# A change to a kernel

A Trainium2 kernel in Tile. Each change is traced through the code before it is run; then its result is given, and at the end why.

## The inputs

From the reference program:

~~~python
D_MODEL = 1024
BATCH = 1
SEQ = 2048
DEPTH = 1
EPS = 1e-6
NEG_INF = -1e30
A_HEADS = 8
A_HEAD_DIM = 64
A_WIDTH = A_HEADS * A_HEAD_DIM
DILATED_PATTERNS = ((128, 1), (512, 4), (2048, 16))
A_BLOCK = 64
REL_BUCKETS = 32
REL_MAX_DISTANCE = 1024
B_HEADS = 8
B_Q_LORA = 256
B_KV_LORA = 128
B_QK_NOPE = 64
B_QK_ROPE = 32
B_V_DIM = 64
B_WIDTH = B_HEADS * B_V_DIM
ROPE_THETA = 10000.0
B_Q_BLOCK = 128
MIX_WIDTH = A_WIDTH + B_WIDTH
IN_PROJ_WIDTH = 3 * A_WIDTH + B_Q_LORA + B_KV_LORA + B_QK_ROPE
N_GROUPS = 4
EXPERTS_PER_GROUP = 8
N_EXPERTS = N_GROUPS * EXPERTS_PER_GROUP
TOP_K_IN_GROUP = 2
EXPERT_FF = 256
MOE_BLOCK = 128
kernel_name = "hymba_dilated_mla_hmoe_encoder"
_drawn_inputs = setup_inputs
def setup_inputs(seed: int = 0) -> dict:
    key = jax.random.key(seed)
    ks = jax.random.split(key, 24)
    f32 = jnp.float32
    nrm = lambda k, shape, fan_in: jax.random.normal(k, shape, f32) * (fan_in ** -0.5)
    gain = lambda k, shape: 1.0 + 0.02 * jax.random.normal(k, shape, f32)
    return {
        "x": jax.random.normal(ks[0], (BATCH, SEQ, D_MODEL), f32),
        "g_attn_norm": gain(ks[1], (DEPTH, D_MODEL)),
        "w_in": nrm(ks[2], (DEPTH, D_MODEL, IN_PROJ_WIDTH), D_MODEL),
        "rel_bias": 0.5 * jax.random.normal(ks[3], (REL_BUCKETS, A_HEADS), f32),
        "g_q_latent": gain(ks[4], (DEPTH, B_Q_LORA)),
        "w_q_up": nrm(ks[5], (DEPTH, B_Q_LORA, B_HEADS * (B_QK_NOPE + B_QK_ROPE)), B_Q_LORA),
        "g_kv_latent": gain(ks[6], (DEPTH, B_KV_LORA)),
        "w_kv_up": nrm(ks[7], (DEPTH, B_KV_LORA, B_HEADS * (B_QK_NOPE + B_V_DIM)), B_KV_LORA),
        "g_out_a": gain(ks[8], (DEPTH, A_WIDTH)),
        "g_out_b": gain(ks[9], (DEPTH, B_WIDTH)),
        "w_out": nrm(ks[10], (DEPTH, MIX_WIDTH, D_MODEL), MIX_WIDTH),
        "g_ffn_norm": gain(ks[11], (DEPTH, D_MODEL)),
        "w_router_group": nrm(ks[12], (DEPTH, D_MODEL, N_GROUPS), D_MODEL),
        "b_router_group": 0.01 * jax.random.normal(ks[13], (DEPTH, N_GROUPS), f32),
        "w_router_expert": nrm(ks[14], (DEPTH, D_MODEL, N_EXPERTS), D_MODEL),
        "b_router_expert": 0.01 * jax.random.normal(ks[15], (DEPTH, N_EXPERTS), f32),
        "w_gate": nrm(ks[16], (DEPTH, N_EXPERTS, D_MODEL, EXPERT_FF), D_MODEL),
        "w_up": nrm(ks[17], (DEPTH, N_EXPERTS, D_MODEL, EXPERT_FF), D_MODEL),
        "w_down": nrm(ks[18], (DEPTH, N_EXPERTS, EXPERT_FF, D_MODEL), EXPERT_FF),
        "g_final": gain(ks[19], (D_MODEL,)),
    }
def setup_inputs(seed=0):
    import zlib
    import numpy as np
    out = dict(_drawn_inputs(seed))
    spreads = {}
    factors = {'g_q_latent': 3.161,
     'g_out_a': 3.303,
     'g_out_b': 3.027,
     'g_ffn_norm': 2.773,
     'b_router_group': 5.816,
     'b_router_expert': 6.113,
     'g_final': 2.838}
    for name, (base, spread) in spreads.items():
        noise = np.random.default_rng([zlib.crc32(name.encode()), seed]).standard_normal(out[name].shape)
        drawn = base * np.exp(spread * noise) if base else spread * noise
        out[name] = __import__('jax').numpy.asarray(drawn.astype(out[name].dtype))
    for name, factor in factors.items():
        out[name] = (out[name] * factor).astype(out[name].dtype)
    return out
~~~

## The kernel

This version passes the check below. Parts that the changes do not touch are left out, as marked.

~~~python
import math
from contextlib import ExitStack
from itertools import chain
import numpy as np
import concourse.bass as bass
import concourse.tile as tile
from concourse import mybir
from concourse.ap import dram_disjoint_views
from concourse.masks import make_identity
F32 = mybir.dt.float32
F32R = mybir.dt.float32r
F16 = mybir.dt.float16
BF16 = mybir.dt.bfloat16
I32 = mybir.dt.int32
AF = mybir.ActivationFunctionType
ALU = mybir.AluOpType
AX = mybir.AxisListType
PSUM = bass.MemoryType.PSUM
S, D = 2048, 1024
NT = 16
# ... lines 21 to 28 left out
class K:
    def __init__(self, tc, io, dram):
        self.tc, self.nc, self.io, self.dram = tc, tc.nc, io, dram
    def rsqrt(self, pool, out, ss, n, inv_n, name):
# ... lines 33 to 36 left out
        yi = y.bitcast(I32)
        nc.vector.tensor_single_scalar(t[:, 3].bitcast(I32), v.bitcast(I32), 1, op=ALU.logical_shift_right)
        nc.vector.tensor_scalar(yi, t[:, 3].bitcast(I32), -1.0, 1597463007.0, op0=ALU.mult, op1=ALU.add)
        nc.vector.tensor_scalar(v, v, -0.5, None, op0=ALU.mult)
        for it in range(3):
            dst = out if it == 2 else y
            if n == 1:
                nc.vector.tensor_scalar(a, y, y, v, op0=ALU.mult, op1=ALU.mult)
                nc.vector.tensor_scalar(dst, a, 1.5, y, op0=ALU.add, op1=ALU.mult)
            else:
                nc.vector.tensor_mul(a, y, y)
                nc.vector.tensor_mul(a, a, v)
                nc.vector.scalar_tensor_tensor(dst, a, 1.5, y, op0=ALU.add, op1=ALU.mult)
    def consts(self, ctx):
        nc, tc, io = self.nc, self.tc, self.io
        self.cp = ctx.enter_context(tc.tile_pool(name="consts", bufs=1))
        self.ident = self.cp.tile([128, 128], F32, name="ident")
        make_identity(nc, self.ident)
        self.css = self.cp.tile([128, 2, NT], F32, name="css")
        self.vbs = self.cp.tile([128, 2], F32, name="vb_scale")
        self.RF = self.cp.tile([128, 68], F32, name="rf")
        self.idx = self.cp.tile([128, E], I32, name="eidx")
        self.novf = self.cp.tile([128, 1], I32, name="novf")
        self.idx2 = self.cp.tile([128, 6], I32, name="eidx2")
        self.glat = self.cp.tile([128, 3], F32, name="glat")
        self.asc = self.cp.tile([128, 4, 2], F32, name="a_scale")
        self.mam = self.cp.tile([128, 6], F32, name="mla_norms")
# ... lines 64 to 66 left out
    def phase1(self):
        nc, tc, io, dr = self.nc, self.tc, self.io, self.dram
        x = io["x"][0].rearrange("(i c) d -> c i d", c=NT)
        w_in = io["w_in"][0].rearrange("(j p) n -> p j n", p=128)
        with ExitStack() as ctx:
            hp = ctx.enter_context(tc.tile_pool(name="hT", bufs=1))
            c3 = ExitStack()
# ... lines 74 to 86 stand in the diff
                for c0, w in cols:
                    nc.sync.dma_start(t.rearrange("p (j n) -> p j n", j=8)[:, :, n:n + w], w_in[:, :, c0:c0 + w])
                    n += w
                return t
            PASS = ((0, 0), (0, 1), (1, 0))
            wp = ctx.enter_context(tc.tile_pool(name="p1w", bufs=1))
            pt = ctx.enter_context(tc.tile_pool(name="p1pt", bufs=2, space=PSUM))
            pm = ctx.enter_context(tc.tile_pool(name="p1pm", bufs=4, space=PSUM))
            c1, c4 = ExitStack(), ExitStack()
            cev = c4.enter_context(tc.tile_pool(name="p1cev", bufs=2, side="right"))
            xp = c1.enter_context(tc.tile_pool(name="p1x", bufs=2))
            xts, xns = {}, {}
            def load_x(c):
                xts[c] = xp.tile([128, D], F32, name="x")
                nc.sync.dma_start(xts[c], x[c])
# ... lines 102 to 108 stand in the diff
            for h in range(2):
                r = rawp.tile([128, 2048], F32, name="raw")
                rv = r[:, :1664].rearrange("p (j n) -> p j n", j=4)
                nc.sync.dma_start(rv, w_in[:, 4 * h:4 * h + 4, 1536:1952])
                wraw.append(rv)
            load_x(1)
            nc.scalar.dma_start(rope, io["rope"])
            def norm_x(c):
                xn = xns[c] = xp.tile([128, D], F32, name="xn", bufs=3)
                ss = sm.tile([128, 2], F32, name="ss")
                nc.scalar.activation(xn, xts[c], AF.Square, accum_out=ss[:, 0:1])
                self.rsqrt(sm, ss[:, 1:2], ss[:, 0:1], 1, 1.0 / D, "rs")
                return ss[:, 1:2]
            def scale_x(c, rs):
                nc.vector.scalar_tensor_tensor(xns[c], xts[c], rs, gb, op0=ALU.mult, op1=ALU.mult)
                if c + 2 < NT:
                    load_x(c + 2)
            def stage_a(c):
                scale_x(c, norm_x(c))
            def stage_b(c):
                xn = xns.pop(c)
                for q in range(2):
                    ps = pt.tile([128, 4, 128], F32, name="pT")
# ... lines 132 to 139 stand in the diff
                for a, b in ((0, 0), (1, 0), (0, 1)):
                    for j in range(8):
                        nc.tensor.matmul(ps[:, :416], hT[a][:, j, c * 128:c * 128 + 128], wcv[b][:, j],
# ... lines 143 to 152 stand in the diff
                    nc.gpsimd.tensor_mul(t[:, i], u, v)
                nc.gpsimd.tensor_sub(x1, t[:, 0], t[:, 1])
# ... lines 155 to 165 stand in the diff
            stage_a(1)
            rs = norm_x(2)
            stage_c(0)
            stage_b(1)
            scale_x(2, rs)
            jobs = [("v", g) for g in range(2)] + [("qk", g) for g in range(4)]
            raws = {}
            ws = {}
            sps = {}
            def fetch(i):
                kind, g = jobs[i]
                raws[i] = load_raw([(1024 + 256 * g, 256)] if kind == "v" else
                                   [(128 * g, 128), (512 + 128 * g, 128)])
# ... lines 179 to 209 stand in the diff
                nc.vector.memset(am[:, 1:2], 0.0)
                jk = qkp.tile([128, 2048], BF16, name="qk_junk", bufs=1)
# ... lines 212 to 233 stand in the diff
                    next(vb, None)
                if c == 8:
                    fetch(0)
                    fetch(1)
                if c == NT - 1:
                    c1.close()
                    qkp = ctx.enter_context(tc.tile_pool(name="p1qk", bufs=2))
                    sps["pool"] = c3.enter_context(tc.tile_pool(name="p1split", bufs=1))
# ... lines 242 to 245 left out
            css2 = self.css.rearrange("p a c -> p (a c)")
            nc.vector.tensor_scalar(self.css[:, 0], self.css[:, 0], 0.5, None, op0=ALU.mult)
            self.rsqrt(sm, css2, css2, 2 * NT, 1.0 / 128, "rq")
            vts = [ev.tile([128, 4, VW], F16, name=f"v_sb{i}", bufs=1) for i in range(2)]
            for t in vts:
                nc.vector.memset(t, 1.0)
            for i, (kind, g) in enumerate(jobs):
                w = ws.pop(i)
                if i == 2:
                    vc = self.v_copies()
                if i == len(jobs) - 1:
                    c3.close()
# ... lines 258 to 265 stand in the diff
                if kind == "v":
                    for c in range(NT):
                        ps = pm.tile([128, 512], F32, name="pm")
                        n = 0
                        for a, b in PASS:
                            for j in range(8):
# ... lines 272 to 283 stand in the diff
                            vt.rearrange("p h n -> p (h n)"))
                else:
                    for hh in range(2):
                        for n4 in range(4):
                            ps = pm.tile([128, 512], F32, name="pm")
                            n = 0
                            for a, b in PASS:
                                for j in range(8):
                                    nc.tensor.matmul(ps, w[b][:, j, hh * 128:hh * 128 + 128],
                                                     hT[a][:, j, n4 * 512:n4 * 512 + 512],
                                                     start=(n == 0), stop=(n == 23))
# ... lines 295 to 303 stand in the diff
                            for t in range(2):
                                nc.sync.dma_start(dr["qk"][2 * g + hh, t, :, n4 * 512:n4 * 512 + 512], qs[t])
    def pow2_scale(self, sm, psp, am, k, scale, inv_dram=None, inv=None, low=1e-30):
        nc = self.nc
        m = sm.tile([128, 8], F32, name="p2")
        ps = psp.tile([128, 4, 128], F32, name="pT")
# ... lines 310 to 330 stand in the diff
        va, v1, v1e, v4, v4e = (dr[n] for n in ("va", "v1", "v1e", "v4", "v4e"))
        for c in range(0, 16, 4):
            nc.sync.dma_start(AP(v1, 8 * c * R, [[8 * R, 4], [128 * R, 15], [1, 8 * R]]),
                              AP(va, (128 * c + 4) * R, [[128 * R, 4], [8 * R, 15], [1, 8 * R]]))
            yield
# ... lines 336 to 349 left out
    def vb_scale(self, pool, psp, sm):
# ... lines 351 to 355 left out
        am = self.cp.tile([128, 4], F32, name="vbmax")
        nc.vector.memset(am[:, 1:2], 0.0)
        yield
        nc.scalar.activation(j.rearrange("p (h n) -> p h n", h=8), w.rearrange("p (h n) -> p h n", h=8)[:, :, 64:128],
                             AF.Square, accum_out=am[:, 0:1])
        nc.vector.tensor_reduce(am[:, 2:3], g, axis=AX.X, op=ALU.max, apply_absolute_value=True)
        yield
        yield from self.pow2_scale(sm, psp, am, 128.0, self.vbs[:, 0:1], None, self.vbs[:, 1:2])
    def bias_tables(self, pool, hi, psp):
        nc, io, dr = self.nc, self.io, self.dram
        a = pool.tile([128, 2048], F32, name="raw")
        b = pool.tile([128, 2048], F32, name="raw")
        cols = {"oh1": (0, 713), "oh4": (720, 672), "oh16": (1400, 256)}
        for n, (c, w) in cols.items():
            nc.sync.dma_start(a[:33, c:c + w], io[n])
        rb = a[:33, 1700:1708]
        nc.vector.memset(rb, -1e30)
        nc.sync.dma_start(a[:32, 1700:1708], io["rel_bias"])
        yield
        oh = [hi[:33, i] for i in range(3)]
        for o, (c, w) in zip(oh, cols.values()):
            nc.vector.tensor_copy(o[:, 0:w], a[:33, c:c + w])
        rbh, rbl = hi[:33, 3, 0:8], hi[:33, 3, 16:24]
        nc.vector.tensor_copy(rbh, rb)
        nc.vector.tensor_sub(rbl, rb, rbh)
        yield
        def table(src, n, dst):
            ps = psp.tile([128, 512], F32, name="pT")
            nc.tensor.matmul(ps[:8, :n], rbh, src, start=True, stop=False)
            nc.tensor.matmul(ps[:8, :n], rbl, src, start=False, stop=True)
            nc.vector.tensor_copy(dst, ps[:8, :n])
        o1 = oh[0][:, 0:736].rearrange("p (d j) -> p d j", j=23)
        for y in range(8):
            sl = b[:8, (y % 4) * 496:(y % 4) * 496 + 496]
            table(o1[:, 0:31, 7 - y:23 - y], 496, sl)
            nc.sync.dma_start(AP(dr["t1"], y * 496, [[8 * 496, 8], [1, 496]]), sl)
            if y % 2:
                yield
        v4 = b[:8, 0:672]
        for d0, d1 in ((0, 4), (4, 7)):
            table(oh[1][:, d0 * 96:d1 * 96], (d1 - d0) * 96, v4[:, d0 * 96:d1 * 96])
        for aa in range(4):
            src = v4[:, (3 - aa) * 96:(7 - aa) * 96]
            nc.sync.dma_start(AP(dr["r4"], aa * 3072, [[384, 8], [1, 384]]), src)
        yield
        v16 = b[:8, 992:1248]
        table(oh[2][:, 0:256], 256, v16)
        nc.sync.dma_start(AP(dr["r16"], 0, [[256, 8], [1, 256]]), v16)
# ... lines 404 to 414 left out
    def pre4(self, step):
        nc, io = self.nc, self.io
        f = lambda t: t[:, 0:1536].rearrange("p (k n) -> p k n", k=2)
        if step == 0:
            self.wq = [f(self.pre2.tile([128, S], F32R, name=n)) for n in ("wq_hi", "wq_lo")]
            self.wqraw = f(self.pre2.tile([128, S], F32, name="wq_raw"))
# ... lines 421 to 423 left out
        else:
            k = step - 1
            g = self.glat[:, k:k + 1]
            nc.scalar.activation(self.wq[1][:, k], self.wqraw[:, k], AF.Square, scale=g, accum_out=self.mam[:, k:k + 1])
            nc.scalar.activation(self.wq[0][:, k], self.wqraw[:, k], AF.Copy, scale=g)
            nc.vector.scalar_tensor_tensor(self.wq[1][:, k], self.wqraw[:, k], g, self.wq[0][:, k],
                                           op0=ALU.mult, op1=ALU.subtract)
    def pre_b(self, step):
# ... lines 432 to 435 left out
        else:
            t = self.pre.tile([128, 8, 256], F32, name="t1").rearrange("p h n -> p (h n)")
            self.cs = t[:, 0:512].rearrange("p (a t n) -> p a t n", a=2, t=NT)
            nc.sync.dma_start(self.cs, io["rope"])
            t = self.pre2.tile([128, S], F32, name="wq_raw")
# ... lines 441 to 443 left out
    def load_qk(self, h, pool):
        nc, dr = self.nc, self.dram
        QA = self.Qs[h, 16] = pool.tile([128, S], F16, name="QA16")
        for t in range(2):
            nc.sync.dma_start(QA[64 * t:64 * t + 64], dr["qk"][h, t, 0:64])
        self.Ks[h] = [pool.tile([128, S], F16, name=n) for n in ("KA", "KB")]
# ... lines 450 to 452 left out
    def phase3(self):
        nc, tc, io, dr = self.nc, self.tc, self.io, self.dram
        self.pre2 = self.c_pre.enter_context(tc.tile_pool(name="p3pre2", bufs=1, side="right"))
        with ExitStack() as ctx:
            q1 = ctx.enter_context(tc.tile_pool(name="p3q", bufs=1))
            wk = ctx.enter_context(tc.tile_pool(name="p3w", bufs=3))
# ... lines 459 to 464 left out
            Qs, Ks, vs = self.Qs, self.Ks, {}
            def perm_q(h, pat, r):
                if r == 0:
                    Qs[h, pat] = q1.tile([128, S], F16, name=f"QA{pat}", bufs=1)
                Q, src = Qs[h, pat], Qs[h, 16]
                if pat == 1:
                    nc.scalar.activation(Q.rearrange("p (t c y) -> p t c y", c=16, y=8)[:, 4 * r:4 * r + 4],
                                         src.rearrange("p (c t y) -> p t c y", c=16, y=8)[:, 4 * r:4 * r + 4], AF.Copy)
                else:
                    nc.scalar.activation(
                        Q.rearrange("p (r t a y) -> p r t a y", r=4, t=4, a=4)[:, r],
                        src.rearrange("p (a r t y) -> p r t a y", a=4, r=4, t=4)[:, r], AF.Copy)
            def load_v(p):
                R = 8 * VW
                t = vp.tile([128, 63, 2, VW], F16, name="v")
                f = t.rearrange("p b h n -> p b (h n)")
                def ld(np_, b0, nb, src):
                    nc.sync.dma_start(f[:np_, b0:b0 + nb], AP(src, p * 2 * VW, [[R, np_], [np_ * R, nb], [1, 2 * VW]]))
                vs[p] = t
# ... lines 484 to 507 left out
            next(vl)
            next(vl)
# ... lines 510 to 512 left out
            list(vl)
# ... lines 514 to 517 left out
            SLOT = {(pat, w): n for pat in (16, 4, 1) for n, w in enumerate(w for p, ws in units if p == pat for w in ws)}
# ... lines 519 to 557 left out
            def qk(s):
                h, pat, ws = seq[s]
                Q = Qs[h, pat]
                KA, KB = Ks[h]
                ps = psS.tile([128, 512], F32, name="S")
                o = 0
                for w in ws:
                    _, nx, na, _ = geom(pat, w)
# ... lines 566 to 570 left out
                state[s] = {"S": ps, "n": o}
            def soft1(s):
# ... lines 573 to 578 left out
                for w in ws:
                    x0, nx, na, nh = geom(pat, w)
                    n = na * nx
                    tb = tab[:, h]
                    out, in0 = sb[:, o:o + n], d["S"][:, o:o + n]
                    if nh == 1:
                        tb = tb[:, ::-1]
                    elif pat == 4:
                        tb = tb.rearrange("p (a x) -> p a x", a=na)[:, :, ::-1][:, :, x0:x0 + nx]
                    else:
                        tb = tb.rearrange("p (a x) -> p a x", a=na)[:, :, x0:x0 + nx]
                    if nh == 2:
                        out, in0 = (t.rearrange("p (a x) -> p a x", a=na) for t in (out, in0))
                    nc.vector.tensor_tensor_reduce(
                        out, in0, tb, scale=-1.0, scalar=1e38, op0=ALU.add, op1=ALU.min,
                        accum_out=res[:, SLOT[pat, w], 65:66])
                    o += n
                d["sb"] = sb
            def soft2(s):
# ... lines 598 to 603 left out
                _, nx, na, nh = geom(pat, ws[0])
# ... lines 605 to 610 left out
                for i in range(nw):
                    dst = pp[:, i * n:i * n + n].rearrange("p (h a x) -> p h a x", h=2, a=na)
                    src = sb[:, i * n:i * n + n].rearrange("p (a h x) -> p h a x", h=2, a=na)
                    nc.gpsimd.tensor_sub(dst, src, res[:, s0 + i, 65:66, None, None].to_broadcast([128, 2, na, nx // 2]))
            def soft3(s):
                pp, n = state[s]["P"], state[s]["n"]
                nc.scalar.activation(pp[:, 0:n], pp[:, 0:n], AF.Exp, scale=self.asc[:, seq[s][0] // 2, 1:2])
            def trans(s):
# ... lines 619 to 621 left out
                hi = wk.tile([128, 4, 128], F16, name="phi", bufs=4)
                lo = wk.tile([128, 4, 128], F16, name="plo", bufs=4)
# ... lines 624 to 633 left out
                for _, i, _, nk in blocks:
# ... lines 635 to 638 left out
                for b0, b1, nk in runs:
                    nc.scalar.activation(hi[:nk, b0:b1], ps[:nk, b0:b1], AF.Copy)
                d["T"] = (hi, lo, blocks, runs, ps)
            def low(s):
                hi, lo, _, runs, ps = state[s]["T"]
                for b0, b1, nk in runs:
                    nc.vector.tensor_sub(lo[:nk, b0:b1], ps[:nk, b0:b1], hi[:nk, b0:b1])
            def pv(s):
                h, pat, ws = seq[s]
                d = state.pop(s)
                hi, lo, blocks = d["T"][:3]
                vt = vs[h // 2]
                u = s % U
                g0, g1 = next(g for g in GROUPS if g[0] <= u < g[1])
# ... lines 653 to 657 left out
                for wi, w in enumerate(ws):
                    bl = [x for x in blocks if x[0] == w]
                    o = ps[:, w0 + wi]
                    for n, (_, b, vb, nk) in enumerate(bl):
                        last = n == len(bl) - 1
                        V = vt[:nk, vb, h % 2]
                        nc.tensor.matmul(o, hi[:nk, b], V[:, 0:65], start=(n == 0), stop=False)
                        nc.tensor.matmul(o[:, 0:64], hi[:nk, b], V[:, 65:129], start=False, stop=False)
                        nc.tensor.matmul(o, lo[:nk, b], V[:, 0:65], start=False, stop=last)
                if u == g1 - 1:
                    idx = SLOT[pat, units[g0][1][0]]
                    nc.scalar.activation(results(h, pat)[:, idx:idx + nw, 0:65], ps[:, :nw], AF.Copy)
# ... lines 670 to 672 left out
            for s in range(NS + 5):
                if s < NS:
# ... lines 675 to 687 left out
                    if u == 5 and h % 2 == 0 and h // 2 + 1 < 4:
                        list(load_v(h // 2 + 1))
# ... lines 690 to 701 left out
                if 0 <= s - 4 < NS:
                    low(s - 4)
                if 0 <= s - 5 < NS:
                    pv(s - 5)
# ... lines 706 to 708 left out
    def qk_scales(self, sm, psp):
        nc = self.nc
        V = nc.vector
        t = sm.tile([128, 16], F32, name="qks", bufs=1)
        ps = psp.tile([128, 4, 128], F32, name="pT")
        nc.tensor.matmul(ps[:, 0, 0:6], self.ones, self.mam, start=True, stop=True)
        V.tensor_copy(t[:, 0:6], ps[:, 0, 0:6])
        g = self.mam[:, 5:6]
# ... lines 717 to 723 left out
        V.tensor_scalar(t[:, 8:10], t[:, 6:8], 16.0, 1e30, op0=ALU.max, op1=ALU.min)
        ti = t.bitcast(I32)
        V.tensor_scalar(ti[:, 8:10], ti[:, 8:10], 1, None, op0=ALU.logical_shift_right)
        V.tensor_scalar(ti[:, 8:10], ti[:, 8:10], float(127 << 22), None, op0=ALU.add)
        V.tensor_single_scalar(ti[:, 10:12], ti[:, 8:10], 0x7F800000, op=ALU.bitwise_and)
        V.tensor_scalar(self.mls.bitcast(I32)[:, 0:2], ti[:, 10:12], -1.0, float((127 + 14 + 127) << 23),
                        op0=ALU.mult, op1=ALU.add)
        V.tensor_scalar(ti[:, 12:14], ti[:, 10:12], -float(14 << 23), None, op0=ALU.add)
# ... lines 732 to 734 left out
    def mla(self):
# ... lines 736 to 738 left out
        with ExitStack() as ctx:
            self.open5()
            pq = ctx.enter_context(tc.tile_pool(name="p4q", bufs=1))
            pp = ctx.enter_context(tc.tile_pool(name="p4", bufs=1))
            names = ("Kh", "Kl", "Qh", "Ql")
            half = [self.slot(i, F16) for i in range(2)]
            QK = [{n: half[i // 2][:, S * (i % 2):S * (i % 2) + S] for i, n in enumerate(names)},
                  {n: pq.tile([128, S], F16, name=n) for n in names}]
            sq, sk, es, l64 = (self.mls[:, i:i + 1] for i in range(4))
# ... lines 748 to 750 left out
            VB = pp.tile([128, NT, 8, VW], F16, name="VB")
            vsc, vinv = self.vbs[:, 0:1], self.vbs[:, 1:2]
            sm = self.sm4 = ctx.enter_context(tc.tile_pool(name="p4sm", bufs=2))
            with ExitStack() as c2:
                self.mla_prep(c2, PASS, VB, ckvT, wkv, QK, vsc)
            self.c_pre.close()
            wk = ctx.enter_context(tc.tile_pool(name="p4w", bufs=3))
# ... lines 758 to 768 left out
            def prep(h, i):
                d = QK[h % 2]
                n4 = i // 2
                sl = slice(512 * n4, 512 * n4 + 512)
                ps = psX.tile([128, 512], F32, name="X")
# ... lines 774 to 777 left out
                else:
                    for j in range(4):
                        nc.tensor.transpose(ps[0:96, 128 * j:128 * j + 128], qraw[h][:, 4 * n4 + j], self.ident)
                    self.put_q(d, ps, sl)
            def maxpass(m, i):
# ... lines 783 to 791 left out
                nc.vector.tensor_reduce(part[m][:, qt, kc:kc + 1], ps, axis=AX.X, op=ALU.max)
                if kc == 3:
                    nc.vector.tensor_reduce(mz[m % 2][:, qt, 96:97], part[m][:, qt], axis=AX.X, op=ALU.max)
            def mrow(m):
                h, n = divmod(m, 4)
                ps = psX.tile([128, 512], F32, name="X")
# ... lines 798 to 802 left out
            def scores(s, j):
# ... lines 804 to 807 left out
                if j == 0:
                    state[s] = (psS.tile([128, 2, 512], F32, name="S"),)
# ... lines 810 to 815 left out
                if j == 1:
                    hi = wk.tile([128, 2, 512], F16, name="hi", bufs=4)
                    p32 = wk.tile([128, 2, 512], F32, name="p32")
                    lo = wk.tile([128, 2, 512], F16, name="lo", bufs=4)
# ... lines 820 to 822 left out
            def lows(s):
                hi, lo, p32 = state[s]
                nc.vector.tensor_sub(lo[:, :, 0:LV], p32[:, :, 0:LV], hi[:, :, 0:LV])
                nc.gpsimd.tensor_sub(lo[:, :, LV:512], p32[:, :, LV:512], hi[:, :, LV:512])
            def pv(s):
                m, kp = divmod(s, 8)
                h, n = divmod(m, 4)
                hi, lo, _ = state.pop(s)
# ... lines 831 to 896 left out
    def put_q(self, d, ps, sl):
        nc, sq = self.nc, self.mls[0:96, 0:1]
        nc.scalar.activation(d["Qh"][0:96, sl], ps[0:96], AF.Copy, scale=sq)
        nc.vector.scalar_tensor_tensor(d["Ql"][0:96, sl], ps[0:96], sq, d["Qh"][0:96, sl], op0=ALU.mult, op1=ALU.subtract)
    def mla_prep(self, ctx, PASS, VB, ckvT, wkv, QK, vsc):
        nc, tc, io, dr = self.nc, self.tc, self.io, self.dram
        wk = ctx.enter_context(tc.tile_pool(name="p2w", bufs=2))
        pt = ctx.enter_context(tc.tile_pool(name="p2t", bufs=2, space=PSUM))
        pq = ctx.enter_context(tc.tile_pool(name="p2q", bufs=2, space=PSUM))
        pv = ctx.enter_context(tc.tile_pool(name="p2v", bufs=1, space=PSUM))
# ... lines 907 to 912 left out
        raw2, cs, gkv = self.raw2, self.cs, self.glat[:, 2:3]
# ... lines 914 to 949 left out
            v = pv.tile([128, 8, 64], F32, name="pv")
# ... lines 951 to 966 left out
        def krows(n4):
# ... lines 968 to 971 left out
            src = ps[64:96].rearrange("p a b -> p (a b)")
# ... lines 973 to 987 left out
                qss["ps"] = px.tile([128, 4, 128], F32, name="xq")
# ... lines 989 to 1032 left out
    def ahead5(self, t):
        nc, tc, io, dr = self.nc, self.tc, self.io, self.dram
        wsrc = io["w_out"][0].rearrange("(a p j) n -> a p j n", a=2, p=128)
        hi, lo = self.wo
# ... lines 1037 to 1066 left out
        if t >= -30:
            m1, m2, m3, sq = self.merge1, self.merge2, self.merge3, self.squares
# ... lines 1069 to 1090 left out
    def funcs5(self):
# ... lines 1092 to 1098 left out
        wk = self.c5n.enter_context(tc.tile_pool(name="p5n", bufs=1, side="right"))
        sm = self.c5n.enter_context(tc.tile_pool(name="p5ns", bufs=3, side="right"))
# ... lines 1101 to 1114 left out
        def newton(ss, inv_n, pool, name, last=False):
# ... lines 1116 to 1124 left out
            for it in range(3):
                dst = o if it == 2 else y
# ... lines 1127 to 1172 left out
        def scale(c):
# ... lines 1174 to 1185 left out
        self.merge1, self.merge2, self.merge3, self.scale = merge1, merge2, merge3, scale
    def phase5(self):
# ... lines 1188 to 1198 left out
        sm = self.sm5 = self.c6.enter_context(tc.tile_pool(name="p5s", bufs=2))
        pr = self.c6.enter_context(tc.tile_pool(name="p5r", bufs=1, space=PSUM, side="right"))
        pgA = self.pgA = self.c6.enter_context(tc.tile_pool(name="p6g", bufs=1, space=PSUM, side="right"))
        with ExitStack() as ctx:
            ctx.push(self.c5n)
            wk = ctx.enter_context(tc.tile_pool(name="p5w", bufs=2))
            w2 = ctx.enter_context(tc.tile_pool(name="p5x", bufs=2))
# ... lines 1206 to 1208 left out
            pt = cps.enter_context(tc.tile_pool(name="p5t", bufs=2, space=PSUM))
# ... lines 1210 to 1212 left out
            merge1, merge2, merge3, scale = self.merge1, self.merge2, self.merge3, self.scale
# ... lines 1214 to 1249 left out
                    nc.vector.tensor_add(x1, d["pt"].rearrange("p a b -> p (a b)"), x1)
                else:
                    n = slice(512 * half, 512 * half + 512)
                    nc.vector.tensor_add(x1[:, n], d["ps"][half], x1[:, n])
                if half != 0:
                    nc.sync.dma_start(dr["x1"][128 * c:128 * c + 128], x1)
            def square(c, half=None):
# ... lines 1257 to 1261 left out
                if half is None:
                    nc.scalar.activation(d["h2"].rearrange("p a b -> p (a b)"), d["x1"], AF.Square,
                                         accum_out=d["ssx"][:, 0:1])
                else:
                    nc.scalar.activation(d["ps"][half], d["x1"][:, 512 * half:512 * half + 512], AF.Square,
                                         accum_out=d["ssx"][:, half:half + 1])
# ... lines 1268 to 1279 left out
            def trans2(c, qs=(0, 1)):
                x1 = st[c]["x1"].rearrange("t (j q) -> t j q", j=8)
                single = c >= NT - 2
                if (c % 2 == 0 or single) and qs[0] == 0:
                    st["hT"] = [w2.tile([128, 8, 256], F32R, name=f"hT{i}", bufs=1) for i in range(1 if single else 2)]
                for q in qs:
# ... lines 1286 to 1291 left out
                    hi, lo = st["hT"]
# ... lines 1293 to 1295 left out
            def logits1(c, lg):
                hT = st.pop("hT")[0].bitcast(F32)
# ... lines 1298 to 1309 left out
            def logits(c):
                hi, lo = st.pop("hT")
# ... lines 1312 to 1328 left out
            def route(g):
                t0, N = GROUPS[g]
                L = LG.pop(g)[:, 0:N]
                V, T = nc.vector, sm.tile([128, 12, 4], F32, name="rt1", bufs=2)
                W = sm.tile([128, 6, 1 if N == 1 else 4, 32], F32, name=f"rt2_{N == 1:d}", bufs=1)[:, :, 0:N]
# ... lines 1334 to 1460 left out
            def choose():
# ... lines 1462 to 1464 left out
                W = sm.tile([128, 2, 32], F32, name="cho", bufs=1)
# ... lines 1466 to 1480 left out
            def bump():
# ... lines 1482 to 1484 left out
                W = sm.tile([128, 2, 32], F32, name="cho", bufs=1)[:, 0]
# ... lines 1486 to 1489 left out
            def finish():
# ... lines 1491 to 1494 left out
                W = sm.tile([128, 6, 1, 32], F32, name="rt2_1", bufs=1)[:, :, 0]
# ... lines 1496 to 1539 left out
                X, Y, Z2 = W[:, 0], W[:, 1], W[:, 2]
# ... lines 1541 to 1620 left out
            def half_split(e, i, w, eng):
                m, half = divmod(i, 2)
                src = stages.pop((e, i))
                if m < 2:
                    hi, lo = (w[0][2 * b + half][:, :, m] for b in range(2))
                    src = src.rearrange("p (j n) -> p j n", j=4)
                else:
                    hi, lo = (t[:, half] for t in w[1])
# ... lines 1629 to 1734 left out
            for _ in logits1(n - 1, pgA.tile([128, 512], F32, name="bank")[:, 0:36]):
# ... lines 1736 to 1782 left out
            self.pp = [self.c0.enter_context(tc.tile_pool(name="p6" + name, bufs=bufs, space=PSUM))
# ... lines 1784 to 1802 left out
            hT = self.trans_h(t2(1), [t2(2)])
# ... lines 1804 to 1827 left out
        ps = self.pp[3].tile([128, 2, 128], F32, name="ph")
# ... lines 1829 to 1837 left out
        ps = self.pp[1].tile([128, 2, 512], F32, name="pd")
# ... lines 1839 to 1847 left out
    def moe(self):
# ... lines 1849 to 1852 left out
        with c0:
            rp = c1.enter_context(tc.tile_pool(name="p6r", bufs=2, side="right"))
            wk = c0.enter_context(tc.tile_pool(name="p6w", bufs=2))
            sm = c0.enter_context(tc.tile_pool(name="p6m", bufs=4))
            one = c0.enter_context(tc.tile_pool(name="p6o", bufs=1))
            pgB, _, pt, _ = self.pp
# ... lines 1859 to 1868 left out
            def split_piece(raw, dst, i, eng=nc.vector):
                m, half = divmod(i, 2)
                src = raw[m][:, 1024 * half:1024 * half + 1024]
                if m < 2:
                    hi, lo = (dst[0][2 * b + half][:, :, m] for b in range(2))
                    src = src.rearrange("p (j n) -> p j n", j=4)
                else:
                    hi, lo = (t[:, half] for t in dst[1])
# ... lines 1877 to 1906 left out
            def trans_h(h, parts=2):
                hT = [wk.tile([128, 2, 128], F32R, name=f"hT{i}") for i in range(parts)]
# ... lines 1909 to 2022 left out
    def final(self):
        nc, tc, io, dr = self.nc, self.tc, self.io, self.dram
        out = io["out"][0].rearrange("(i c) d -> c i d", c=NT)
        with ExitStack() as ctx:
            wk = ctx.enter_context(tc.tile_pool(name="p7w", bufs=NT))
# ... lines 2028 to 2077 left out
    inv = np.float32(10000.0) ** (-(np.arange(16, dtype=np.float32) / np.float32(16)))
# ... lines 2079 to 2133 left out
~~~

## The check

Each version is built for the chip and then run in the instruction-level simulator with its race detector on. The run must end, and the outputs must be finite and agree with the reference within bounds. A version can fail by a data race, a semaphore race, a deadlock, NaN or inf, wrong values, a read of memory that it has not written, or a refusal by the build. The simulator fills memory that was never written with NaN and refuses most reads of bytes that still belong to an earlier tile. Tile gives a tile its slot at its first write; tiles of one tag take their slots in the order in which the code first writes them, while other ready work may be reordered; a deadlock over slots is found when the kernel is built.

## Change 1, to the kernel above

~~~diff
--- before.py
+++ after.py
@@ -74,13 +74,19 @@
             rawp = c3.enter_context(tc.tile_pool(name="p1raw", bufs=2, side="right"))
             sm = ctx.enter_context(tc.tile_pool(name="p1sm", bufs=2))
             ev = ctx.enter_context(tc.tile_pool(name="p1ev", bufs=2))
-            hT = [hp.tile([128, 8, S], F32R, name="hT_hi"), hp.tile([128, 8, S], F32R, name="hT_lo")]
+            hT = [hp.tile([128, 8, S], F16, name="hT_hi"), hp.tile([128, 8, S], F16, name="hT_lo")]
+            xs = hp.tile([128, 2], F32, name="hscale")
+            wsc = [hp.tile([128, 3], F32, name=f"wscale{i}") for i in range(3)]
             sq = [hp.tile([128, 2], F32, name=f"qkscale{i}") for i in range(2)]
             gmax = hp.tile([128, 1], F32, name="gmax")
             vsc = hp.tile([128, 1], F32, name="va_scale")
-            def split(hi, lo, src):
-                nc.scalar.activation(hi, src, AF.Copy)
-                nc.vector.tensor_sub(lo, src, hi)
+            def split(hi, lo, src, sc):
+                nc.scalar.activation(hi, src, AF.Copy, scale=sc)
+                nc.vector.scalar_tensor_tensor(lo, src, sc, hi, op0=ALU.mult, op1=ALU.subtract)
+            def weight_scale(am, w, out):
+                nc.vector.memset(am[:, 2:3], 1.0)
+                yield from self.pow2_scale(sm, pt, am, 1.0, w[:, 0:1], None, w[:, 1:2])
+                nc.vector.tensor_scalar(w[:, 2:3], w[:, 1:2], xs[:, 1:2], out, op0=ALU.mult, op1=ALU.mult)
             def load_raw(cols):
                 t = rawp.tile([128, 2048], F32, name="raw")
                 n = 0
@@ -102,7 +108,7 @@
             load_x(0)
             gb = xp.tile([128, D], F32, name="g_attn", bufs=1)
             nc.scalar.dma_start(gb, AP(io["g_attn_norm"], 0, [[0, 128], [1, D]]))
-            wc = [wp.tile([128, 8 * 416], F32R, name="wc_hi"), wp.tile([128, 8 * 416], F32R, name="wc_lo")]
+            wc = [wp.tile([128, 8 * 416], F16, name="wc_hi"), wp.tile([128, 8 * 416], F16, name="wc_lo")]
             wcv = [t.rearrange("p (j n) -> p j n", j=8) for t in wc]
             rope = cev.tile([128, 2, NT, 16], F32, name="rope", bufs=1)
             wraw = []
@@ -132,8 +138,7 @@
                     for j in range(4):
                         nc.tensor.transpose(ps[:, j], xn[:, (4 * q + j) * 128:(4 * q + j + 1) * 128], self.ident)
                     sl = (slice(None), slice(4 * q, 4 * q + 4), slice(c * 128, c * 128 + 128))
-                    nc.scalar.activation(hT[0][sl], ps, AF.Copy)
-                    nc.vector.tensor_sub(hT[1][sl], ps, hT[0][sl])
+                    split(hT[0][sl], hT[1][sl], ps, xs[:, 0:1])
             def stage_c(c):
                 ps = pm.tile([128, 512], F32, name="pm")
                 n = 0
@@ -143,10 +148,11 @@
                                          start=(n == 0), stop=(n == 23))
                         n += 1
                 cj = cev.tile([128, 256], BF16, name="c_junk")
-                nc.scalar.activation(cj, ps[:, 0:256], AF.Square, accum_out=self.css[:, 0, c:c + 1])
-                nc.scalar.activation(cj[:, 0:128], ps[:, 256:384], AF.Square, accum_out=self.css[:, 1, c:c + 1])
+                o = wsc[2][:, 2:3]
+                nc.scalar.activation(cj, ps[:, 0:256], AF.Square, scale=o, accum_out=self.css[:, 0, c:c + 1])
+                nc.scalar.activation(cj[:, 0:128], ps[:, 256:384], AF.Square, scale=o, accum_out=self.css[:, 1, c:c + 1])
                 cs = cev.tile([128, 416], F32, name="c_sb")
-                nc.scalar.activation(cs, ps[:, :416], AF.Copy)
+                nc.scalar.activation(cs, ps[:, :416], AF.Copy, scale=o)
                 t = cev.tile([128, 4, 16], F32, name="c_rope")
                 x1, x2, co, si = cs[:, 384:400], cs[:, 400:416], rope[:, 0, c], rope[:, 1, c]
                 for i, (u, v) in enumerate(((x1, co), (x2, si), (x1, si), (x2, co))):
@@ -155,11 +161,19 @@
                 nc.gpsimd.tensor_add(x2, t[:, 2], t[:, 3])
                 nc.sync.dma_start(dr["c"][c], cs)
             def split_c(h):
-                split(wcv[0][:, 4 * h:4 * h + 4], wcv[1][:, 4 * h:4 * h + 4], wraw[h])
+                split(wcv[0][:, 4 * h:4 * h + 4], wcv[1][:, 4 * h:4 * h + 4], wraw[h], wsc[2][:, 0:1])
                 cj = cev.tile([128, 256], BF16, name="c_junk")
                 nc.scalar.activation(cj[:, 0:128].rearrange("p (j n) -> p j n", j=4), wraw[h][:, :, 384:416], AF.Square,
                                      accum_out=self.mam[:, 3 + h:4 + h])
+            am = sm.tile([128, 4], F32, name="vmax")
+            nc.vector.tensor_reduce(am[:, 2:3], gb, axis=AX.X, op=ALU.max, apply_absolute_value=True)
+            nc.vector.tensor_copy(gmax, am[:, 2:3])
+            self.pow2(sm.tile([128, 8], F32, name="p2"), gmax, gmax, float(D), xs[:, 0:1], xs[:, 1:2])
             stage_a(0)
+            am = sm.tile([128, 4], F32, name="vmax")
+            for h in range(2):
+                nc.scalar.activation(wcv[h][:, 0:4], wraw[h], AF.Square, accum_out=am[:, h:h + 1])
+            list(weight_scale(am, wsc[2], 1.0))
             split_c(0)
             stage_b(0)
             split_c(1)
@@ -179,31 +193,34 @@
             def split_job(i):
                 if i % 2 == 0:
                     if 0 not in sps:
-                        sps[0] = [sps["pool"].tile([128, 2048], F32R, name="w_hi"),
-                                  sps["pool"].tile([128, 2048], F32R, name="w_lo")]
+                        sps[0] = [sps["pool"].tile([128, 2048], F16, name="w_hi"),
+                                  sps["pool"].tile([128, 2048], F16, name="w_lo")]
                     w = sps[0]
                 else:
                     w = [t[:, :2048] for t in wc]
                 kind, g = jobs[i]
                 r = raws.pop(i)
+                sc = wsc[0 if kind == "v" else g % 2 + 1][:, 0:1]
                 if kind == "v":
-                    split(w[0], w[1], r)
+                    split(w[0], w[1], r, sc)
                 else:
                     for q in range(2):
                         src = r.rearrange("p (j q h n) -> p j q h n", j=8, q=2, h=2)[:, :, q]
                         dst = [t.rearrange("p (j h q n) -> p j h q n", j=8, h=2, q=2)[:, :, :, q] for t in w]
-                        split(dst[0], dst[1], src)
+                        split(dst[0], dst[1], src, sc)
                 ws[i] = [t.rearrange("p (j n) -> p j n", j=8) for t in w]
             def vscale():
                 am = sm.tile([128, 4], F32, name="vmax")
                 for i in range(2):
                     nc.scalar.activation(hT[0][:, :, 1792:], raws[i].rearrange("p (j n) -> p j n", j=8), AF.Square, accum_out=am[:, i:i + 1])
                     yield
-                nc.vector.tensor_reduce(am[:, 2:3], gb, axis=AX.X, op=ALU.max, apply_absolute_value=True)
-                nc.vector.tensor_copy(gmax, am[:, 2:3])
-                nc.vector.tensor_copy(self.mam[:, 5:6], am[:, 2:3])
+                nc.vector.tensor_copy(am[:, 2:3], gmax)
+                nc.vector.tensor_copy(self.mam[:, 5:6], gmax)
                 yield
                 yield from self.pow2_scale(sm, pt, am, float(D), vsc, dr["va_inv"])
+                a2 = sm.tile([128, 4], F32, name="vmax")
+                nc.vector.tensor_copy(a2[:, 0:2], am[:, 0:2])
+                yield from weight_scale(a2, wsc[0], vsc)
             def qkscale(i):
                 g = jobs[i][1]
                 am = sm.tile([128, 4], F32, name="vmax")
@@ -212,22 +229,27 @@
                 nc.scalar.activation(jk, raws[i], AF.Square, accum_out=am[:, 0:1])
                 nc.vector.tensor_copy(am[:, 2:3], gmax)
                 s2 = sq[g % 2]
+                a2 = sm.tile([128, 4], F32, name="vmax")
+                nc.vector.tensor_copy(a2[:, 0:2], am[:, 0:2])
                 yield from self.pow2_scale(sm, pt, am, float(D), s2[:, 0:1], None, s2[:, 1:2], low=16.0)
+                yield from weight_scale(a2, wsc[g % 2 + 1], s2[:, 0:1])
                 a = self.asc[:, g]
                 nc.vector.tensor_scalar(a[:, 0:1], s2[:, 0:1], s2[:, 0:1], 8.0, op0=ALU.mult, op1=ALU.mult)
                 nc.vector.tensor_scalar(a[:, 1:2], s2[:, 1:2], s2[:, 1:2], -0.125, op0=ALU.mult, op1=ALU.mult)
                 yield
             vs = vscale()
             tb = c1.enter_context(tc.tile_pool(name="p1tb", bufs=2, space=PSUM))
-            tables = self.bias_tables(rawp, hT[0][:, :, 1280:2048], tb)
+            tables = self.bias_tables(rawp, xp.tile([128, 4, 768], F32R, name="onehot", bufs=1), tb)
             vb = self.vb_scale(rawp, pt, sm)
             for c in range(NT):
                 if 0 < c < NT - 1:
                     stage_b(c + 1)
                 if c + 3 < NT:
                     stage_a(c + 3)
-                if c in (10, 11, 12, 13, 14):
+                if c >= 9:
                     next(vs, None)
+                    if c >= 13:
+                        next(vs, None)
                 if c in (0, 2, 3, 4, 5, 6, 7, 8):
                     next(tables, None)
                 if c in (2, 4, 5, 6):
@@ -258,8 +280,8 @@
                     self.pre3()
                 if i + 1 < len(jobs):
                     if jobs[i + 1][0] == "qk":
-                        qs_steps = qkscale(i + 1)
-                        next(qs_steps)
+                        for _ in qkscale(i + 1):
+                            pass
                     split_job(i + 1)
                 if i + 2 < len(jobs):
                     fetch(i + 2)
@@ -272,12 +294,10 @@
                                 nc.tensor.matmul(ps[:, :256], hT[a][:, j, c * 128:c * 128 + 128], w[b][:, j],
                                                  start=(n == 0), stop=(n == 23))
                                 n += 1
-                        if i == 1 and c in (4, 8):
-                            next(qs_steps, None)
                         vt = vts[c % 2]
                         pv = ps[:, :256].rearrange("p (h n) -> p h n", h=4)
-                        nc.scalar.activation(vt[:, :, 0:64], pv, AF.Copy, scale=vsc)
-                        nc.vector.scalar_tensor_tensor(vt[:, :, 65:129], pv, vsc, vt[:, :, 0:64],
+                        nc.scalar.activation(vt[:, :, 0:64], pv, AF.Copy, scale=wsc[0][:, 2:3])
+                        nc.vector.scalar_tensor_tensor(vt[:, :, 65:129], pv, wsc[0][:, 2:3], vt[:, :, 0:64],
                                                        op0=ALU.mult, op1=ALU.subtract)
                         nc.sync.dma_start(
                             AP(dr["va"], (c * 128 * 8 + 4 * g) * VW, [[8 * VW, 128], [1, 4 * VW]]),
@@ -295,9 +315,7 @@
                                     n += 1
                             if i >= 3 or n4 % 2:
                                 next(vc, None)
-                            if hh == 0 and n4 in (1, 3):
-                                next(qs_steps, None)
-                            s2 = sq[g % 2][:, 0:1]
+                            s2 = wsc[g % 2 + 1][:, 2:3]
                             qs = [qkp.tile([128, 512], F16, name=f"qk_sb{t}") for t in range(2)]
                             nc.scalar.activation(qs[0], ps, AF.Copy, scale=s2)
                             nc.vector.scalar_tensor_tensor(qs[1], ps, s2, qs[0], op0=ALU.mult, op1=ALU.subtract)
@@ -310,21 +328,22 @@
         nc.tensor.matmul(ps[:, 0, 0:2], self.ones, am[:, 0:2], start=True, stop=True)
         yield
         nc.vector.tensor_copy(m[:, 4:6], ps[:, 0, 0:2])
-        nc.vector.tensor_add(m[:, 0:1], m[:, 4:5], m[:, 5:6])
+        nc.vector.tensor_add(m[:, 7:8], m[:, 4:5], m[:, 5:6])
         nc.vector.tensor_mul(m[:, 6:7], am[:, 2:3], am[:, 2:3])
-        nc.vector.scalar_tensor_tensor(m[:, 0:1], m[:, 0:1], k, m[:, 6:7], op0=ALU.mult, op1=ALU.mult)
-        nc.vector.tensor_scalar(m[:, 1:2], m[:, 0:1], low, 1e30, op0=ALU.max, op1=ALU.min)
-        mi = m.bitcast(I32)
-        nc.vector.tensor_scalar(mi[:, 1:2], mi[:, 1:2], 1, None, op0=ALU.logical_shift_right)
-        nc.vector.tensor_scalar(mi[:, 1:2], mi[:, 1:2], float(127 << 22), None, op0=ALU.add)
-        nc.vector.tensor_single_scalar(mi[:, 2:3], mi[:, 1:2], 0x7F800000, op=ALU.bitwise_and)
-        nc.vector.tensor_scalar(scale.bitcast(I32), mi[:, 2:3], -1.0, float((127 + 14 + 127) << 23),
-                                op0=ALU.mult, op1=ALU.add)
-        dst = mi[:, 3:4] if inv is None else inv.bitcast(I32)
-        nc.vector.tensor_scalar(dst, mi[:, 2:3], -float(14 << 23), None, op0=ALU.add)
+        self.pow2(m, m[:, 7:8], m[:, 6:7], k, scale, inv, low)
         if inv_dram is not None:
             nc.sync.dma_start(inv_dram, m[:, 3:4])
         yield
+    def pow2(self, m, u, v, k, scale, inv, low=1e-30):
+        V = self.nc.vector
+        V.scalar_tensor_tensor(m[:, 0:1], u, k, v, op0=ALU.mult, op1=ALU.mult)
+        V.tensor_scalar(m[:, 1:2], m[:, 0:1], low, 1e30, op0=ALU.max, op1=ALU.min)
+        mi = m.bitcast(I32)
+        V.tensor_scalar(mi[:, 1:2], mi[:, 1:2], 1, None, op0=ALU.logical_shift_right)
+        V.tensor_scalar(mi[:, 1:2], mi[:, 1:2], float(127 << 22), None, op0=ALU.add)
+        V.tensor_single_scalar(mi[:, 2:3], mi[:, 1:2], 0x7F800000, op=ALU.bitwise_and)
+        V.tensor_scalar(scale.bitcast(I32), mi[:, 2:3], -1.0, float((127 + 14 + 127) << 23), op0=ALU.mult, op1=ALU.add)
+        V.tensor_scalar(mi[:, 3:4] if inv is None else inv.bitcast(I32), mi[:, 2:3], -float(14 << 23), None, op0=ALU.add)
     def v_copies(self):
         nc, dr = self.nc, self.dram
         R = 8 * VW
~~~

### Trace

1. Hunks in order.
 - Setup: `hT` becomes F16. `xs`, three `wsc` tiles and `weight_scale` are added. `split` takes a scale.
 - `wc`: now F16.
 - `stage_b`: calls `split` with `xs[:, 0:1]`.
 - `stage_c`: evacuates with `wsc[2][:, 2:3]`.
 - `split_c` and prologue: `gmax`, `xs`, sums of squares of `wraw`, then `wsc[2]`.
 - `split_job`, `vscale`, `qkscale`: scaled splits, plus extra `vmax`, `p2` and `pT` tiles.
 - Tables: `onehot` in `xp` replaces a slice of `hT`.
 - Loop: `vs` is stepped from c=9, twice from c=13.
 - Jobs: `qkscale` runs to its end, and the `qs_steps` calls go. Evacuations use `wsc`.
 - `pow2_scale`: its tail moves to `pow2`.

2. Who writes `xs` before its first read? `tensor_reduce` on `gb` fills `am[:, 2:3]`, this is copied to `gmax`, and `self.pow2(..., gmax, gmax, float(D), xs[:, 0:1], xs[:, 1:2])` writes both columns. The first readers are `weight_scale` and `stage_b(0)`, both later. `pow2` writes m columns 0, 1 and 2 before reading each. With `inv` given, column 3 is neither written nor read.

3. Does the value fit F16? The bound is sqrt(1024)·gmax, about 34.6, whose power of two is 32. The scale is 2^14/32 = 512, so the largest possible h is under 2^15, below the F16 limit. For the c weights the sum of squares is near 416, root 20.4, power 16, scale 1024. A typical weight becomes 32 and its low part about 2^-7, with a smallest step of 2^-24. Hi plus lo keeps about 22 bits, and the omitted lo·lo product is about 2^-22 relative. Typical partial sums near 5e5 sit in fp32 PSUM.

4. Is the scaling undone? `wsc[2][:, 2:3]` is inv_w · inv_x · 1.0. Square applies its scale before squaring, so `css` gets the true sum. `cs` is scaled by the same factor before rope. For v the third factor is `vsc`; for qk it is `s2[:, 0:1]`. The old code multiplied by exactly those, and the new factors are powers of two.

5. Which weights does each scale cover? Both v jobs use `wsc[0]`, made from `am[:, 0:2]` of raws 0 and 1. A qk job uses `wsc[g % 2 + 1]`. At i=1, `qkscale(2)` writes `wsc[1]`; at i=2 `qkscale(3)` writes `wsc[2]` while g=0 evacuates from `wsc[1]`. At i=4 (g=2, `wsc[1]`) `wsc[2]` is rewritten for g=3. The old `wsc[2]` users, the `stage_c` calls among them, precede this in program order and Tile tracks the WAR. No clash arises.

6. Prologue squares: `wcv[h][:, 0:4]` is [128, 4, 416], matching `wraw[h]`. The F16 results are at most about 0.03 and are junk; `accum_out` is fp32. `split_c(0)` and `split_c(1)` then overwrite all eight j of both tiles. `am[:, 2:3]` is set to 1.0 by the memset. `self.ones` is now read earlier than before; its write stands in lines not shown, so only its presence in an earlier routine such as `consts` can be presumed.

7. Trips of `vs`: c=9 squares raws[0], fetched at c=8; c=10 squares raws[1]; c=11 copies; c=12 issues the first ones matmul. c=13 finishes it, and the second call issues the weight matmul. c=14 finishes `pow2`, and its second call writes `wsc[0][:, 2:3]`. At c=15 the generator is exhausted and `next(vs, None)` returns. The junk goes to columns 1792 onward, the home of c=14 and 15. `stage_b(14)` comes at c=13, after both junk writes. The first `split_job(0)` call is in omitted lines, but the pool it needs opens at c=15.

8. Can slots lock? `pT` has two. The weight `pT` at c=13 is followed by two from `stage_b(15)` at c=14, before the copy that frees it appears in the code. But it holds only one of the two slots: the first tile of `stage_b(15)` takes the other, and the second follows there once `split` has read the first, without that copy. The old schedule had the same crossing, but it is the other slot that closes this. For `vmax`, `am` and `a2` in `vscale` hold the two slots. `qkscale`'s two tiles follow after both are dead, and within it `a2` needs only the other slot. `p2` never has more than two live.

9. Tables: `onehot` is [128, 4, 768]. `hi[:33, i]` uses i 0 to 2, and `hi[:33, 3]` holds `rbh` and `rbl`. `o1` reads at most element 30·23+22 = 712, and 713 were written. The printed yields come to seven, so the eighth call at c=8 issues the last table before `c1.close()` at c=15. It adds 12 KiB to `xp`, while `hT` gives back 64 KiB and `wc` 13 KiB. Both matmul operands there stay F32R; in the main products both are F16.

10. Operand rules: `scalar_tensor_tensor(lo, src, sc, hi)` in `stage_b` has one PSUM tensor, `ps`, and SBUF for the rest. No narrow write goes to PSUM. Activation scale as a [128,1] pointer is legal. `tensor_scalar` in `weight_scale` has fp32 pointers, or a pointer and an immediate.

11. The qk split is the less plain case. `dst` is [128, 8, 2, 64], three free dims, and the op changes from `tensor_sub` to `scalar_tensor_tensor`. The Trainium skill's page on DVE operands says the three-by-3-D tensor-tensor layout carries no immediate; it does not state the scalar form's limit. Source strides are 256, 64, 1, so h and n merge into [8, 128]. Destination strides are 256, 128, 1, so j and h merge into [16, 64]. Each pattern reduces to two dims alone, though not to a common shape. A refusal would need a limit of two free dims and no per-operand merging; the printed lines do not settle this.

12. `pow2_scale` still writes m[:, 3] when `inv` is None, and only `vscale` gives `inv_dram`, with `inv` None. The sum moved to m[:, 7:8], which nothing else uses. `low=16.0` is passed through. Completing `qkscale` early also writes `asc[:, g]` before phase 3.

13. Weighing: no certain fault was found. The residual risks are the three-dim scalar split (a refusal) and slightly altered rounding. The riskiest access is the junk Square into `hT[0][:, :, 1792:]` from c=9, closed by `stage_b(c + 1)` reaching block 14 only at c=13. The forecast is a pass.

Verdict before the run: it passes the check (chance of passing: 76 in 100).

### Result

The version passed the check. It also gave the right result on a Trainium2 chip.

## Why change 1 passed

A near version read memory that it had not written, or went out of bounds:

~~~text
RuntimeError: Attempt to read data for sbuf tensor wscale0_112 (id: 21) accessed memory that's uninitialized
~~~

From that version to this one:

~~~diff
--- before.py
+++ after.py
@@ -249,4 +249,6 @@
                 if c >= 9:
                     next(vs, None)
+                    if c >= 13:
+                        next(vs, None)
                 if c in (0, 2, 3, 4, 5, 6, 7, 8):
                     next(tables, None)
~~~

The delicate place is the count of `next(vs, None)` calls. `vscale` now yields seven times: two Squares, the `gmax` copies, two yields in the first `pow2_scale`, and two in the one inside `weight_scale`. The line that writes `w[:, 2:3]` comes after the seventh yield, so it needs an eighth call.

The near version calls once per trip for c = 9 to 15, which is seven calls. The generator stops with `wsc[0][:, 0:1]` and `[:, 1:2]` written and column 2 unwritten. The v evacuation, `scale=wsc[0][:, 2:3]`, then reads it, and the message names `wscale0`. The rule that decides is the checker's, shown by the message: bytes never written may as a rule not be read as an activation's `scale`. The count comes from the code.

With `if c >= 13: next(vs, None)` there are ten calls. The eighth is the second call at c = 14, before any v job evacuates. The last two calls meet an exhausted generator harmlessly. The other generators that reach `weight_scale` are safe: `list(weight_scale(am, wsc[2], 1.0))` and `for _ in qkscale(i + 1)` run to the end. The chip result was also right.

The trace in hindsight. The forecast was right. Step 7 decided it: it traces the calls from c=9 and puts the write of `wsc[0][:, 2:3]` at the second call of c=14. Recounted, that is call eight of ten. Step 13 ranked the junk Square into `hT[0][:, :, 1792:]` as the riskiest access, while the near version broke on the column that step 7 had already closed. The passing build settles step 11's doubt about the three-dim scaled split, and the run settles step 6's doubt about `self.ones`, whose write is in left-out lines. Step 7 also leaned on an unseen first `split_job(0)`, and the run bears that out.

To carry over. When a change adds yields to a generator that a loop steps with `next(g, None)`, count the yields against the calls. Statements after the last yield need one call more than there are yields, and a shortfall is silent until something reads what they should have written.
